# A change to a kernel

A Trainium2 kernel in Tile. Each change is traced through the code before it is run; then its result is given, and at the end why.

## The inputs

From the reference program:

~~~python
D_MODEL = 1024
BATCH = 1
SEQ = 512
DEPTH = 2
GRID_W = 64
CHUNK = 128
Q_BLOCK = 128
N_HEADS = 8
N_KV_HEADS = 2
HEAD_DIM = 64
GQA_GROUP = N_HEADS // N_KV_HEADS
ATTN_WIDTH = N_HEADS * HEAD_DIM
KV_WIDTH = N_KV_HEADS * HEAD_DIM
SG_HEADS = 8
SG_HEAD_DIM = 64
SG_WIDTH = SG_HEADS * SG_HEAD_DIM
MIX_WIDTH = ATTN_WIDTH + SG_WIDTH
IN_WIDTH = ATTN_WIDTH + 2 * KV_WIDTH + 2 * SG_WIDTH
D_FF = 2816
CONV_W = 3
ROPE_THETA = 10000.0
EPS = 1e-6
kernel_name = "hybrid_gmlp_gqa_axialrope_convffn"
_drawn_inputs = setup_inputs
def setup_inputs(seed: int = 0) -> dict:
    key = jax.random.key(seed)
    ks = jax.random.split(key, 17)
    f32 = jnp.float32
    nrm = lambda k, shape, scale: jax.random.normal(k, shape, f32) * scale
    gain = lambda k, shape: 1.0 + 0.05 * jax.random.normal(k, shape, f32)
    return {
        "x": jax.random.normal(ks[0], (BATCH, SEQ, D_MODEL), f32),
        "attn_norm_g": gain(ks[1], (DEPTH, D_MODEL)),
        "w_in": nrm(ks[2], (DEPTH, D_MODEL, IN_WIDTH), D_MODEL ** -0.5),
        "q_norm_g": gain(ks[3], (DEPTH, HEAD_DIM)),
        "k_norm_g": gain(ks[4], (DEPTH, HEAD_DIM)),
        "sg_norm_g": gain(ks[5], (DEPTH, SG_HEADS, SG_HEAD_DIM)),
        "sg_w": nrm(ks[6], (DEPTH, SG_HEADS, CHUNK, CHUNK), 0.5 * CHUNK ** -0.5),
        "sg_b": gain(ks[7], (DEPTH, SG_HEADS, CHUNK)),
        "attn_out_g": gain(ks[8], (DEPTH, ATTN_WIDTH)),
        "sg_out_g": gain(ks[9], (DEPTH, SG_WIDTH)),
        "w_o": nrm(ks[10], (DEPTH, MIX_WIDTH, D_MODEL), MIX_WIDTH ** -0.5),
        "ffn_norm_g": gain(ks[11], (DEPTH, D_MODEL)),
        "w_up": nrm(ks[12], (DEPTH, D_MODEL, 2 * D_FF), D_MODEL ** -0.5),
        "conv_w": nrm(ks[13], (DEPTH, CONV_W, 2 * D_FF), CONV_W ** -0.5),
        "conv_b": nrm(ks[14], (DEPTH, 2 * D_FF), 0.02),
        "w_down": nrm(ks[15], (DEPTH, D_FF, D_MODEL), D_FF ** -0.5),
    }
def setup_inputs(seed=0):
    import zlib
    import numpy as np
    out = dict(_drawn_inputs(seed))
    spreads = {}
    factors = {'sg_norm_g': 3.57, 'conv_b': 3.65}
    for name, (base, spread) in spreads.items():
        noise = np.random.default_rng([zlib.crc32(name.encode()), seed]).standard_normal(out[name].shape)
        drawn = base * np.exp(spread * noise) if base else spread * noise
        out[name] = __import__('jax').numpy.asarray(drawn.astype(out[name].dtype))
    for name, factor in factors.items():
        out[name] = (out[name] * factor).astype(out[name].dtype)
    return out
~~~

## The kernel

This version passes the check below.

~~~python
from contextlib import ExitStack
import numpy as np
import concourse.bass as bass
import concourse.tile as tile
from concourse import mybir
from concourse.masks import make_identity
from concourse._compat import with_exitstack
F32 = mybir.dt.float32
F32R = mybir.dt.float32r
I32 = mybir.dt.int32
AF = mybir.ActivationFunctionType
ALU = mybir.AluOpType
AX = mybir.AxisListType
P = 128
S = 512
D = 1024
KT = D // P
NT = S // P
DEPTH = 2
HD = 64
NH = 8
NKV = 2
DFF = 2816
NCT = DFF // P
EPS = 1e-6
GROUPS = [8, 8, 4, 2]
GCOLS = [256, 256, 512, 1024]
RAW_BUFS, SPL_BUFS, K8_BUFS, K2_BUFS = 4, 6, 8, 25
AHEAD_LOAD, AHEAD_SPLIT = 6, 3
PROG_AT = """
U00 U01 U02 U03 U10 U12 U13 U20 U11 K U21 Q0 U22 U23 Q1 U30 U31 U32 U33 G0
G1 G3 C00 C01 C02 C10 C11 C03 C12 G2 A0 C13 M0 M3 M1 M2 N0 N1 N3 N2
T00 T01 C20 T10 C23 C21 n A1 T13 L0 T02 T03 A2 C22 T11 T12 L1 L2 A3 B
C30 C32 C31 C33 L3 T20 O0 O1 T22 T23 T21 T30 D0 T31 R0 R1 R2 R3 O2 T32
Q2 T33 O3 S C40 D1 C41 C42 C43 C50 C51 C52 C53 S T40 T41 T42 T43 Q3 T50
T51 T52 T53 O4 C60 C61 C62 C63 C70 C72 O5 S C71 T60 C73 T61 T62 T63 S q0
q1 q2 T70 T71 T72 T73 O6 O7 P0 P1 q3 S S P2 P3 r S Z0 Z1 S
Z2 Z3 Z4 Z5 Z6 Z7
"""
PK_AN, PK_FN, PK_AO, PK_SO, PK_SB, PK_CW, PK_CB, PK_N = 0, 8, 16, 20, 24, 32, 32 + 3 * 2 * NCT, 32 + 4 * 2 * NCT
IN_W = {"vv": 512, "a1": 512, "u": 512, "a2": 256}
IN_K = {"vv": 2, "a1": 2, "u": 2, "a2": 4}
def ffn_order():
    order = []
    ng = len(GROUPS)
    for g in range(ng):
        lo = sum(GROUPS[:g])
        for j in range(lo, lo + GROUPS[g]):
            order.append(("up", j))
            if g > 0 and j == lo + 1 and g < ng - 1:
                order.append(("dn", g - 1))
    order.append(("dn", ng - 2))
    order.append(("dn", ng - 1))
    return order
def chunk_plan():
    plan = []
    for l in range(DEPTH):
        for nm in ("vv", "a1", "u", "a2"):
            plan += [((nm, l, i), IN_K[nm] * IN_W[nm]) for i in range(KT // IN_K[nm])]
            if nm == "a2":
                plan.append((("ws", l, 0), NH * P))
        for nm in ("so", "ao"):
            plan += [((nm, l, c, i), 1024) for c in range(2) for i in range(2)]
        for kind, i in ffn_order():
            if kind == "up":
                plan += [(("up", l, i, h), 1024) for h in range(2)]
            else:
                n, w = GROUPS[i], GCOLS[i]
                plan += [(("dn", l, i, q, h), n * w // 2) for q in range(D // w) for h in range(2)]
    return plan
PLAN = chunk_plan()
CH = 1024
class WStream:
    def __init__(self, nc, wdram, raw_pool, split_pool, ahead_load, ahead_split):
        self.nc, self.w = nc, wdram
        self.raw_pool, self.split_pool = raw_pool, split_pool
        self.al, self.as_ = ahead_load, ahead_split
        self.offs = []
        o = 0
        for _, n in PLAN:
            self.offs.append(o)
            o += n
        self.raw, self.spl = {}, {}
        self.loaded = self.split = self.pos = 0
    def chunk(self, i):
        o, n = self.offs[i] * P, PLAN[i][1]
        return self.w[o:o + n * P].rearrange("(p n) -> p n", p=P)
    def load_to(self, n):
        while self.loaded < min(n, len(PLAN)):
            i = self.loaded
            n_el = PLAN[i][1]
            t = self.raw_pool.tile([P, CH], F32, name="wraw")
            self.nc.sync.dma_start(out=t[:, 0:n_el], in_=self.chunk(i))
            self.raw[i] = t
            self.loaded += 1
    def split_to(self, n):
        nc = self.nc
        while self.split < min(n, len(PLAN)):
            i = self.split
            key, n_el = PLAN[i]
            raw = self.raw.pop(i)
            t = self.split_pool.tile([P, 2, CH], F32R, name="wspl")
            pieces = 2 if i == 0 or pool_lo(key) else 1
            st = n_el // pieces
            for a in range(0, n_el, st):
                e = slice(a, a + st)
                nc.scalar.activation(out=t[:, 0, e], in_=raw[:, e], func=AF.Copy)
                lo = nc.gpsimd if pool_lo(key) else nc.vector
                lo.tensor_tensor(out=t[:, 1, e], in0=raw[:, e], in1=t[:, 0, e].bitcast(F32), op=ALU.subtract)
            self.spl[i] = t
            self.split += 1
    def advance(self):
        self.load_to(self.pos + 1 + self.as_)
        self.split_to(self.pos + 1 + self.as_)
        self.load_to(self.pos + 1 + self.al)
    def next(self, key):
        i = self.pos
        assert PLAN[i][0] == key, (PLAN[i][0], key)
        self.advance()
        self.pos += 1
        return self.spl.pop(i)
def pool_lo(key):
    return key[0] in POOL_LO
ROPE_ENG = (0, 0)
WARM = 8
POOL_LO = ("u", "a2", "so", "ao")
@with_exitstack
def trunk_kernel(ctx: ExitStack, tc: tile.TileContext, xT, wts, pk, gq, rope, out):
    nc = tc.nc
    V, A, G, T = nc.vector, nc.scalar, nc.gpsimd, nc.tensor
    const = ctx.enter_context(tc.tile_pool(name="const", bufs=1))
    xp = ctx.enter_context(tc.tile_pool(name="xp", bufs=1))
    rawp = ctx.enter_context(tc.tile_pool(name="rawp", bufs=RAW_BUFS))
    splp = ctx.enter_context(tc.tile_pool(name="splp", bufs=SPL_BUFS))
    k8p = ctx.enter_context(tc.tile_pool(name="k8p", bufs=K8_BUFS))
    k2p = ctx.enter_context(tc.tile_pool(name="k2p", bufs=K2_BUFS))
    tiny = ctx.enter_context(tc.tile_pool(name="tiny", bufs=1))
    psp = ctx.enter_context(tc.tile_pool(name="psp", bufs=8, space=bass.MemoryType.PSUM))
    def k2(name="k2", dt=F32):
        return k2p.tile([P, 512], dt, tag="k2", name=name)
    def k8(name="k8", dt=F32):
        return k8p.tile([P, 4, 512], dt, tag="k8", name=name)
    def ps(name="ps"):
        return psp.tile([P, 512], F32, tag="ps", name=name)
    def tn(n, name, dt=F32):
        return tiny.tile([P, n], dt, tag=f"tiny_{name}_{n}", name=name)
    ones = const.tile([P, P], F32, name="ones")
    V.memset(ones, 1.0)
    ones_r = const.tile([P, P], F32R, name="ones_r")
    G.tensor_copy(out=ones_r, in_=ones)
    warm = const.tile([P, 1], F32, name="warm")
    V.memset(warm, 0.0)
    A.activation(out=warm, in_=warm, func=AF.Gelu_apprx_tanh)
    x_sb = [xp.tile([P, 512], F32, name=f"x{d}") for d in range(KT)]
    ws = WStream(nc, wts, rawp, splp, ahead_load=AHEAD_LOAD, ahead_split=AHEAD_SPLIT)
    pk0 = const.tile([P, KT], F32, name="pk0")
    nc.scalar.dma_start(out=pk0, in_=pk[:, 0, PK_AN:PK_AN + KT])
    n0 = PLAN[0][1]
    raw0 = rawp.tile([P, CH], F32, name="wraw")
    for i in range(2):
        nc.sync.dma_start(out=x_sb[i], in_=xT[:, i, :])
        nc.sync.dma_start(out=raw0[:, i * n0 // 2:(i + 1) * n0 // 2], in_=ws.chunk(0)[:, i * n0 // 2:(i + 1) * n0 // 2])
    ws.raw[0] = raw0
    ws.loaded = 1
    for i in range(1, 4):
        nc.sync.dma_start(out=x_sb[2 * i], in_=xT[:, 2 * i, :])
        nc.sync.dma_start(out=x_sb[2 * i + 1], in_=xT[:, 2 * i + 1, :])
        ws.load_to(i + 1)
    ident = const.tile([P, P], F32, name="ident")
    make_identity(nc, ident)
    wb = ps("warmup")
    for i in range(WARM):
        T.matmul(wb[:, 0:P], lhsT=ones, rhs=ones, start=True, stop=True)
    pk_sb = const.tile([P, DEPTH, PK_N], F32, name="pk_sb")
    nc.sync.dma_start(out=pk_sb, in_=pk)
    def rsqrt(v, y, n, name):
        t = tn(n, name + "t", I32)
        a = tn(n, name + "a")
        V.tensor_scalar(out=t, in0=v.bitcast(I32), scalar1=1, scalar2=None, op0=ALU.logical_shift_right)
        V.tensor_scalar(out=y.bitcast(I32), in0=t, scalar1=-1, scalar2=0x5F3759DF, op0=ALU.mult, op1=ALU.add)
        for _ in range(3):
            V.tensor_tensor(out=a, in0=y, in1=y, op=ALU.mult)
            V.scalar_tensor_tensor(out=a, in0=a, scalar=-0.5, in1=v, op0=ALU.mult, op1=ALU.mult)
            V.scalar_tensor_tensor(out=y, in0=a, scalar=1.5, in1=y, op0=ALU.add, op1=ALU.mult)
    def sq_accumulate(acc, src, first):
        if first:
            A.activation(out=acc, in_=src, func=AF.Square)
        else:
            sq = k2("sq")
            A.activation(out=sq, in_=src, func=AF.Square)
            G.tensor_tensor(out=acc, in0=acc, in1=sq, op=ALU.add)
    def row_rsqrt(acc, width, name):
        bank = ps()
        for b in range(NT):
            T.matmul(bank[:, b:b + 1], lhsT=acc[:, b * P:(b + 1) * P], rhs=ones[:, 0:1], start=(b == 0), stop=(b == NT - 1))
        v = tn(NT, name + "v")
        V.tensor_scalar(out=v, in0=bank[:, 0:NT], scalar1=1.0 / width, scalar2=EPS, op0=ALU.mult, op1=ALU.add)
        r = tn(NT, name + "r")
        rsqrt(v, r, NT, name)
        return r
    def row_broadcast(r):
        rh, rl = tn(NT, "rh", F32R), tn(NT, "rl")
        V.tensor_copy(out=rh, in_=r)
        V.tensor_tensor(out=rl, in0=r, in1=rh.bitcast(F32), op=ALU.subtract)
        bank = ps()
        for i, part in enumerate((rh.bitcast(F32), rl)):
            diag = k2("diag", F32R).rearrange("p (b j) -> p b j", b=NT)
            V.tensor_tensor(out=diag, in0=ident.unsqueeze(1).to_broadcast([P, NT, P]),
                            in1=part.unsqueeze(2).to_broadcast([P, NT, P]), op=ALU.mult)
            T.matmul(bank, lhsT=ones_r, rhs=diag, start=(i == 0), stop=(i == 1))
        rb = k2("rb")
        A.activation(out=rb, in_=bank, func=AF.Copy)
        return rb
    def split_x(d, gcol):
        hi, lo = k2("xh", F32R), k2("xl", F32R)
        A.activation(out=hi, in_=x_sb[d], func=AF.Copy, scale=gcol)
        V.scalar_tensor_tensor(out=lo, in0=x_sb[d], scalar=gcol, in1=hi.bitcast(F32), op0=ALU.mult, op1=ALU.subtract)
        return hi, lo
    def mm3(out, lh, ll, rh, rl, start, stop):
        T.matmul(out, lhsT=lh, rhs=rh, start=start, stop=False)
        T.matmul(out, lhsT=lh, rhs=rl, start=False, stop=False)
        T.matmul(out, lhsT=ll, rhs=rh, start=False, stop=stop)
    xs = [None] * KT
    sqacc = None
    for l in range(DEPTH):
        def col(o):
            return pk_sb[:, l, o:o + 1]
        if l == 0:
            sqacc = k2("sqacc")
            for d in range(KT):
                if d % 2 == 0 and d > 0:
                    ws.split_to(d // 2 + 1)
                xs[d] = split_x(d, pk0[:, d:d + 1])
                if d == 0:
                    ws.split_to(1)
                if d > 0:
                    sq_accumulate(sqacc, x_sb[d - 1], d == 1)
            sq_accumulate(sqacc, x_sb[KT - 1], False)
        gq_sb = const.tile([P, P], F32, name="gq_sb")
        tc.keep_in_program_order(nc.sync.dma_start(out=gq_sb, in_=gq[l, 0:P].partition_broadcast(P)))
        sgn_bc = k2("sgn")
        tc.keep_in_program_order(nc.sync.dma_start(out=sgn_bc, in_=gq[l, P:640].partition_broadcast(P)))
        rope_sb = k2("rope").rearrange("p (t b d) -> p t b d", t=2, b=NT)
        tc.keep_in_program_order(nc.sync.dma_start(out=rope_sb, in_=rope))
        tab = const.tile([P, 4, NT, HD], F32, name="tab")
        for i, (g0, c) in enumerate(((0, 1.0), (64, -0.125))):
            gsl = gq_sb[:, g0:g0 + HD]
            if c != 1.0:
                G.tensor_scalar(out=gsl, in0=gsl, scalar1=c, scalar2=1.0, op0=ALU.mult, op1=ALU.mult)
            G.tensor_tensor(out=tab[:, 2 * i], in0=rope_sb[:, 0], in1=gsl.unsqueeze(1).to_broadcast([P, NT, HD]), op=ALU.mult)
            for hf in range(2):
                for sw in range(2):
                    o, s_ = hf * 32 + sw * 16, hf * 32 + (1 - sw) * 16
                    G.tensor_tensor(out=tab[:, 2 * i + 1, :, o:o + 16], in0=rope_sb[:, 1, :, o:o + 16],
                                    in1=gsl[:, s_:s_ + 16].unsqueeze(1).to_broadcast([P, NT, 16]), op=ALU.mult)
        def in_group(nm, korder, hooks=None):
            width = IN_W[nm]
            banks = [ps(f"{nm}_{b}") for b in range(NT)]
            for c in range(4):
                w = ws.next((nm, l, c))
                wv = w[:, :, 0:2 * width].rearrange("p t (k n) -> p t k n", k=2)
                if korder:
                    seq = [(k, b) for k in range(2) for b in range(NT)]
                else:
                    seq = [(k, b) for b in range(NT) for k in range(2)]
                if korder and c == 0:
                    hi, lo = xs[0]
                    for lt, rt, first in ((hi, 0, True), (lo, 0, False), (hi, 1, False)):
                        for b in range(NT):
                            T.matmul(banks[b][:, 0:width], lhsT=lt[:, b * P:(b + 1) * P], rhs=wv[:, rt, 0], start=first, stop=False)
                    seq = seq[NT:]
                for k, b in seq:
                    kt = c * 2 + k
                    hi, lo = xs[kt]
                    sl = slice(b * P, (b + 1) * P)
                    mm3(banks[b][:, 0:width], hi[:, sl], lo[:, sl], wv[:, 0, k], wv[:, 1, k], kt == 0, kt == KT - 1)
                if hooks and c in hooks:
                    hooks[c]()
            return banks
        def qk_stat(ssq, bank, b, nh):
            sq = k2("sq")
            A.activation(out=sq[:, 0:nh * HD], in_=bank[:, 0:nh * HD], func=AF.Square)
            V.reduce_sum(out=ssq[:, b * nh:(b + 1) * nh], in_=sq[:, 0:nh * HD].rearrange("p (h d) -> p h d", h=nh), axis=AX.X)
        def qk_norm(ssq, banks, nh, name):
            s3 = ssq.rearrange("p (b h) -> p b h", b=NT)
            V.tensor_tensor(out=s3, in0=s3, in1=r2.unsqueeze(2).to_broadcast([P, NT, nh]), op=ALU.mult)
            V.tensor_scalar(out=ssq, in0=ssq, scalar1=1.0 / HD, scalar2=EPS, op0=ALU.mult, op1=ALU.add)
            f = tn(NT * nh, name + "f")
            rsqrt(ssq, f, NT * nh, name)
            f3 = f.rearrange("p (b h) -> p b h", b=NT)
            V.tensor_tensor(out=f3, in0=f3, in1=r.unsqueeze(2).to_broadcast([P, NT, nh]), op=ALU.mult)
            qn = k8("qn")
            for b in range(NT):
                V.tensor_tensor(out=qn[:, b, 0:nh * HD].rearrange("p (h d) -> p h d", h=nh),
                                in0=banks[b][:, 0:nh * HD].rearrange("p (h d) -> p h d", h=nh),
                                in1=f[:, b * nh:(b + 1) * nh].unsqueeze(2).to_broadcast([P, nh, HD]), op=ALU.mult)
            return qn
        def rope_pair(eng, qn, h0, ti):
            src = qn[:, :, h0 * HD:(h0 + 2) * HD].rearrange("p b (h d) -> p b h d", h=2)
            rot, tmp = k2("rot"), k2("rtmp")
            r4 = rot.rearrange("p (b h d) -> p b h d", b=NT, h=2)
            t4 = tmp.rearrange("p (b h d) -> p b h d", b=NT, h=2)
            eng.tensor_tensor(out=r4, in0=src, in1=tab[:, 2 * ti].unsqueeze(2).to_broadcast([P, NT, 2, HD]), op=ALU.mult)
            for hf in range(2):
                for sw in range(2):
                    o, s_ = hf * 32 + sw * 16, hf * 32 + (1 - sw) * 16
                    eng.tensor_tensor(out=t4[:, :, :, o:o + 16], in0=src[:, :, :, s_:s_ + 16],
                                      in1=tab[:, 2 * ti + 1, :, o:o + 16].unsqueeze(2).to_broadcast([P, NT, 2, 16]), op=ALU.mult)
            eng.tensor_tensor(out=rot, in0=rot, in1=tmp, op=ALU.add)
            return rot
        def transpose4(rot):
            bank = ps("tr")
            for b in range(NT):
                T.transpose(bank[:, b * P:(b + 1) * P], rot[:, b * P:(b + 1) * P], ident)
            return bank
        lohalf, hihalf = slice(0, 64), slice(64, 128)
        qt = [None, None]
        qs = [None] * NH
        def q_stacks(pi, bank):
            for par in range(2):
                h = 2 * pi + par
                if h % 4 == 0:
                    qt[h // 4] = k8("qs", F32R)
                a, o = (lohalf, hihalf) if par == 0 else (hihalf, lohalf)
                st = qt[h // 4][:, h % 4]
                A.activation(out=st[a], in_=bank[a], func=AF.Copy)
                V.tensor_tensor(out=st[o], in0=bank[a], in1=st[a].bitcast(F32), op=ALU.subtract)
                qs[h] = st
        def k_stacks(bank):
            kt_ = k8("kk", F32R)
            res = []
            for par in range(2):
                a, o = (lohalf, hihalf) if par == 0 else (hihalf, lohalf)
                kh, kl = kt_[:, 2 * par], kt_[:, 2 * par + 1]
                for d_ in (a, o):
                    A.activation(out=kh[d_], in_=bank[a], func=AF.Copy)
                    V.tensor_tensor(out=kl[d_], in0=bank[a], in1=kh[a].bitcast(F32), op=ALU.subtract)
                res.append((kh, kl))
            return res
        vvx, kk, rots = {}, [], {}
        def vv_stat():
            vvg = vvx["g"]
            ss = tn(NT * NH, "ssv")
            for b in range(NT):
                sq = k2("sq")
                A.activation(out=sq, in_=vvg[:, b], func=AF.Square)
                V.reduce_sum(out=ss[:, b * NH:(b + 1) * NH], in_=sq.rearrange("p (h d) -> p h d", h=NH), axis=AX.X)
            V.tensor_scalar(out=ss, in0=ss, scalar1=1.0 / HD, scalar2=EPS, op0=ALU.mult, op1=ALU.add)
            vvx["r"] = tn(NT * NH, "rsv")
            rsqrt(ss, vvx["r"], NT * NH, "sv")
            vvx["h"], vvx["l"] = k8("vh", F32R), k8("vl", F32R)
        def vv_norm(b):
            vvg, rs, vh, vl = vvx["g"], vvx["r"], vvx["h"], vvx["l"]
            V.tensor_tensor(out=vvg[:, b].rearrange("p (h d) -> p h d", h=NH), in0=vvg[:, b].rearrange("p (h d) -> p h d", h=NH),
                            in1=rs[:, b * NH:(b + 1) * NH].unsqueeze(2).to_broadcast([P, NH, HD]), op=ALU.mult)
            G.tensor_tensor(out=vvg[:, b], in0=vvg[:, b], in1=sgn_bc, op=ALU.mult)
            A.activation(out=vh[:, b], in_=vvg[:, b], func=AF.Copy)
            V.tensor_tensor(out=vl[:, b], in0=vvg[:, b], in1=vh[:, b].bitcast(F32), op=ALU.subtract)
        vb = in_group("vv", True)
        r = row_rsqrt(sqacc, D, "rx")
        r2 = tn(NT, "r2")
        V.tensor_tensor(out=r2, in0=r, in1=r, op=ALU.mult)
        vvx["g"] = k8("vvg")
        for b in range(NT):
            A.activation(out=vvx["g"][:, b], in_=vb[b], func=AF.Gelu_apprx_tanh, scale=r[:, b:b + 1])
        vv_stat()
        for b in range(NT):
            vv_norm(b)
        ab = in_group("a1", False)
        ssq1 = tn(NT * 6, "qass")
        for b in range(NT):
            qk_stat(ssq1, ab[b], b, 6)
        qn1 = qk_norm(ssq1, ab, 6, "qa")
        vs = const.tile([P, NKV, NT, P], F32R, name="vs")
        for b in range(NT):
            vsrc = ab[b][:, 384:512].rearrange("p (h d) -> p h d", h=NKV)
            A.activation(out=vs[:, :, b, 0:HD], in_=vsrc, func=AF.Copy, scale=r[:, b:b + 1])
            V.scalar_tensor_tensor(out=vs[:, :, b, HD:P], in0=vsrc, scalar=r[:, b:b + 1], in1=vs[:, :, b, 0:HD].bitcast(F32),
                                   op0=ALU.mult, op1=ALU.subtract)
        krot = rope_pair(V, qn1, 0, 1)
        rots[0] = rope_pair(G, qn1, 2, 0)
        rots[1] = rope_pair(V, qn1, 4, 0)
        wa2 = []
        ssq2 = tn(NT * 4, "qbss")
        cb = []
        def a2_unit(b):
            if b == 0:
                wa2.extend(ws.next(("a2", l, c)).rearrange("p t (k n) -> p t k n", k=4) for c in range(2))
            cb.append(ps("a2"))
            for kt in range(KT):
                hi, lo = xs[kt]
                sl = slice(b * P, (b + 1) * P)
                w = wa2[kt // 4]
                mm3(cb[b][:, 0:256], hi[:, sl], lo[:, sl], w[:, 0, kt % 4], w[:, 1, kt % 4], kt == 0, kt == KT - 1)
        def a2_chain():
            rots["qn"] = qk_norm(ssq2, cb, 4, "qb")
        def a2_rope(i):
            rots[2 + i] = rope_pair(V if ROPE_ENG[i] else G, rots["qn"], 2 * i, 0)
        def scores(h, b):
            kh, kl = kk[h // 4]
            if b == 0:
                pts[h] = ({}, tiny.tile([P, NT], F32, tag="m4", name="m4", bufs=3), tiny.tile([P, NT], F32, tag="sm", name="sm", bufs=3))
            pt, m4, sm = pts[h]
            bank = ps("sc")
            lt = qs[h][:, b * P:(b + 1) * P]
            T.matmul(bank, lhsT=lt, rhs=kh, start=True, stop=False)
            T.matmul(bank, lhsT=lt, rhs=kl, start=False, stop=True)
            V.tensor_reduce(out=m4[:, b:b + 1], in_=bank, axis=AX.X, op=ALU.min)
            p = k2("p")
            A.activation(out=p, in_=bank, func=AF.Exp, scale=-1.0, bias=m4[:, b:b + 1], accum_out=sm[:, b:b + 1])
            V.reciprocal(out=sm[:, b:b + 1], in_=sm[:, b:b + 1])
            G.tensor_scalar(out=p, in0=p, scalar1=sm[:, b:b + 1], scalar2=1.0, op0=ALU.mult, op1=ALU.mult)
            pt[b] = p
        ats = []
        att = [None]
        asq = [None]
        pair = []
        pts, pT = {}, {}
        def tr_p(h, s):
            if s == 0:
                pT[h] = (k8("ph", F32R), k8("pl", F32R))
            ph, pl = pT[h]
            pt = pts[h][0]
            bank = ps("pT")
            for b in range(NT):
                T.transpose(bank[:, b * P:(b + 1) * P], pt[b][:, s * P:(s + 1) * P], ident)
            A.activation(out=ph[:, s], in_=bank, func=AF.Copy)
            V.tensor_tensor(out=pl[:, s], in0=bank, in1=ph[:, s].bitcast(F32), op=ALU.subtract)
        def pv(h):
            ph, pl = pT.pop(h)
            bank = ps("pv")
            for s in range(NT):
                T.matmul(bank, lhsT=vs[:, h // 4, s], rhs=ph[:, s], start=(s == 0), stop=False)
            for s in range(NT):
                T.matmul(bank, lhsT=vs[:, h // 4, s], rhs=pl[:, s], start=False, stop=(s == NT - 1))
            if h % 2 == 0:
                pair.append(k2("att"))
            at = pair[-1]
            a, o = (lohalf, hihalf) if h % 2 == 0 else (hihalf, lohalf)
            A.activation(out=at[a], in_=bank[o], func=AF.Copy)
            V.tensor_tensor(out=at[a], in0=at[a], in1=bank[a], op=ALU.add)
        def pair_split(pi):
            at = pair[pi]
            if pi % 2 == 0:
                att[0] = k8("ats", F32R)
            hi, lo = att[0][:, 2 * (pi % 2)], att[0][:, 2 * (pi % 2) + 1]
            A.activation(out=hi, in_=at, func=AF.Copy, scale=col(PK_AO + pi))
            V.scalar_tensor_tensor(out=lo, in0=at, scalar=col(PK_AO + pi), in1=hi.bitcast(F32), op0=ALU.mult, op1=ALU.subtract)
            ats.append((hi, lo))
        def pair_square(pi):
            at = pair[pi]
            if pi == 0:
                asq[0] = k2("asq")
                A.activation(out=asq[0], in_=at, func=AF.Square)
            else:
                sq = k2("sq")
                A.activation(out=sq, in_=at, func=AF.Square)
                V.tensor_tensor(out=asq[0], in0=asq[0], in1=sq, op=ALU.add)
        sgx = {}
        def mix(hp):
            if hp == 0:
                sgx["w"] = ws.next(("ws", l, 0)).rearrange("p t (h q) -> p t h q", h=NH)
            w, sgo, vh, vl = sgx["w"], vvx["u"], vvx["h"], vvx["l"]
            bank = ps("mix")
            for j in range(2):
                h = 2 * hp + j
                hs = slice(h * HD, (h + 1) * HD)
                mm3(bank[:, j * 256:(j + 1) * 256], w[:, 0, h], w[:, 1, h], vh[:, :, hs], vl[:, :, hs], True, True)
            for j in range(2):
                h = 2 * hp + j
                hs = slice(h * HD, (h + 1) * HD)
                V.scalar_tensor_tensor(out=sgo[:, :, hs], in0=bank[:, j * 256:(j + 1) * 256].rearrange("p (c d) -> p c d", c=NT),
                                       scalar=col(PK_SB + h), in1=sgo[:, :, hs], op0=ALU.add, op1=ALU.mult)
        sss = tn(NT, "sss")
        def sg_square(b):
            sq = k2("sq")
            A.activation(out=sq, in_=vvx["u"][:, b], func=AF.Square, accum_out=sss[:, b:b + 1])
        def sg_norm():
            V.tensor_scalar(out=sss, in0=sss, scalar1=1.0 / 512, scalar2=EPS, op0=ALU.mult, op1=ALU.add)
            sgx["r"] = tn(NT, "rsg")
            rsqrt(sss, sgx["r"], NT, "sg")
        def sg_scale(b):
            sgo = vvx["u"]
            V.tensor_scalar(out=sgo[:, b], in0=sgo[:, b], scalar1=sgx["r"][:, b:b + 1], scalar2=None, op0=ALU.mult)
        sgs = []
        def sg_tr(f):
            bank = ps("sgt")
            for b in range(NT):
                T.transpose(bank[:, b * P:(b + 1) * P], vvx["u"][:, b, f * P:(f + 1) * P], ident)
            hi, lo = k2("sgh", F32R), k2("sgl", F32R)
            A.activation(out=hi, in_=bank, func=AF.Copy, scale=col(PK_SO + f))
            V.scalar_tensor_tensor(out=lo, in0=bank, scalar=col(PK_SO + f), in1=hi.bitcast(F32), op0=ALU.mult, op1=ALU.subtract)
            sgs.append((hi, lo))
        wo = {}
        def out_mm(kind, dt, src):
            c = dt // 4
            if (kind, c) not in wo:
                wo[kind, c] = [ws.next((kind, l, c, i)).rearrange("p t (k n) -> p t k n", k=2) for i in range(2)]
            bank = ps(kind)
            cs = slice((dt % 4) * P, (dt % 4 + 1) * P)
            for f in range(4):
                wv = wo[kind, c][f // 2]
                mm3(bank, wv[:, 0, f % 2, cs], wv[:, 1, f % 2, cs], src[f][0], src[f][1], f == 0, f == 3)
            return bank
        nsg = [0]
        def sg_out():
            dt = nsg[0]
            nsg[0] += 1
            bank = out_mm("so", dt, sgs)
            V.tensor_tensor(out=x_sb[dt], in0=x_sb[dt], in1=bank, op=ALU.add)
        ub, wu = {}, []
        def u_unit(c, b):
            if b == 0:
                wu.append(ws.next(("u", l, c)).rearrange("p t (k n) -> p t k n", k=2))
            if c == 0:
                ub[b] = ps("u")
            for k in range(2):
                kt = 2 * c + k
                hi, lo = xs[kt]
                sl = slice(b * P, (b + 1) * P)
                mm3(ub[b], hi[:, sl], lo[:, sl], wu[c][:, 0, k], wu[c][:, 1, k], kt == 0, kt == KT - 1)
        def u_evac(b):
            if b == 0:
                vvx["u"] = k8("u")
            A.activation(out=vvx["u"][:, b], in_=ub[b], func=AF.Gelu_apprx_tanh, scale=r[:, b:b + 1])
        newxs = [None] * KT
        def ao_out(dt):
            nonlocal sqacc
            bank = out_mm("ao", dt, ats)
            if dt == 0:
                sgx["rb"] = row_broadcast(sgx["ra"])
                sqacc = k2("sqacc")
            tm = k2("aot")
            V.tensor_tensor(out=tm, in0=bank, in1=sgx["rb"], op=ALU.mult)
            V.tensor_tensor(out=x_sb[dt], in0=x_sb[dt], in1=tm, op=ALU.add)
            newxs[dt] = split_x(dt, col(PK_FN + dt))
            sq_accumulate(sqacc, x_sb[dt], dt == 0)
        steps = {
            "U": u_unit, "G": u_evac, "Z": ao_out,
            "K": lambda: kk.extend(k_stacks(transpose4(krot))),
            "Q": lambda n: q_stacks(n, transpose4(rots[n])),
            "C": scores, "T": tr_p, "O": pv,
            "A": lambda n: (a2_unit(n), qk_stat(ssq2, cb[n], n, 4)),
            "B": a2_chain, "D": a2_rope,
            "M": mix, "N": sg_square, "n": sg_norm, "L": sg_scale, "R": sg_tr, "S": sg_out,
            "P": pair_split, "q": pair_square,
            "r": lambda: sgx.update(ra=row_rsqrt(asq[0], 512, "ra")),
            "b": lambda: sgx.update(rb=row_broadcast(sgx["ra"])),
        }
        def run(prog):
            for tok in prog.split():
                steps[tok[0]](*(int(c) for c in tok[1:]))
        run(PROG_AT)
        xs = newxs
        rb, rf, held = [None], [None], [None]
        gt = {}
        gpair = [None]
        def up(j):
            banks = [ps("upg"), ps("upv")]
            wv = [ws.next(("up", l, j, hf)).rearrange("p t (k n) -> p t k n", k=4) for hf in range(2)]
            seq = [(k, i) for k in range(KT) for i in range(2)] if j == 0 else [(k, i) for i in range(2) for k in range(KT)]
            for n, (k, i) in enumerate(seq):
                cs = slice(i * P, (i + 1) * P)
                mm3(banks[i], wv[k // 4][:, 0, k % 4, cs], wv[k // 4][:, 1, k % 4, cs], xs[k][0], xs[k][1], k == 0, k == KT - 1)
                if j == 1 and n == KT - 1:
                    rb[0] = row_broadcast(rf[0])
                    up_post(0, held[0])
            if j == 0:
                rf[0] = row_rsqrt(sqacc, D, "rf")
                held[0] = banks
            else:
                up_post(j, banks)
        def up_post(j, banks):
            t = []
            ht = k8("ht")
            for i in range(2):
                ct = i * NCT + j
                h = ht[:, i]
                V.tensor_tensor(out=h, in0=banks[i], in1=rb[0], op=ALU.mult)
                tt = ht[:, 2 + i]
                A.activation(out=tt, in_=h, func=AF.Identity, scale=col(PK_CW + 2 * NCT + ct), bias=col(PK_CB + ct))
                V.scalar_tensor_tensor(out=tt[:, 1:S], in0=h[:, 0:S - 1], scalar=col(PK_CW + ct), in1=tt[:, 1:S],
                                       op0=ALU.mult, op1=ALU.add)
                V.scalar_tensor_tensor(out=tt[:, 0:S - 1], in0=h[:, 1:S], scalar=col(PK_CW + 4 * NCT + ct), in1=tt[:, 0:S - 1],
                                       op0=ALU.mult, op1=ALU.add)
                t.append(tt)
            A.activation(out=t[0], in_=t[0], func=AF.Silu)
            V.tensor_tensor(out=t[0], in0=t[0], in1=t[1], op=ALU.mult)
            if j % 2 == 0:
                gpair[0] = k8("g", F32R)
            hi, lo = gpair[0][:, 2 * (j % 2)], gpair[0][:, 2 * (j % 2) + 1]
            A.activation(out=hi, in_=t[0], func=AF.Copy)
            V.tensor_tensor(out=lo, in0=t[0], in1=hi.bitcast(F32), op=ALU.subtract)
            gt[j] = (hi, lo)
        def down(g):
            nonlocal sqacc, xs
            n, w = GROUPS[g], GCOLS[g]
            c0 = sum(GROUPS[:g])
            last = g == len(GROUPS) - 1
            nxt = [None] * KT
            for q in range(D // w):
                wv = [ws.next(("dn", l, g, q, hf))[:, :, 0:n * w // 2].rearrange("p t (k n) -> p t k n", k=n // 2) for hf in range(2)]
                for i in range(w // P):
                    dt = q * (w // P) + i
                    cs = slice(i * P, (i + 1) * P)
                    bank = ps("dn")
                    for c in range(n):
                        hi, lo = gt[c0 + c]
                        wc = wv[c // (n // 2)]
                        ci = c % (n // 2)
                        mm3(bank, wc[:, 0, ci, cs], wc[:, 1, ci, cs], hi, lo, c == 0, c == n - 1)
                    if last and l == DEPTH - 1 and dt == KT - 1:
                        for hs, eng in ((slice(0, 256), nc.sync), (slice(256, 512), nc.scalar)):
                            V.tensor_tensor(out=x_sb[dt][:, hs], in0=x_sb[dt][:, hs], in1=bank[:, hs], op=ALU.add)
                            eng.dma_start(out=out[:, dt, hs], in_=x_sb[dt][:, hs])
                        continue
                    V.tensor_tensor(out=x_sb[dt], in0=x_sb[dt], in1=bank, op=ALU.add)
                    if last:
                        if l == DEPTH - 1:
                            nc.sync.dma_start(out=out[:, dt, :], in_=x_sb[dt])
                        else:
                            gc = pk_sb[:, l + 1, PK_AN + dt:PK_AN + dt + 1]
                            nxt[dt] = split_x(dt, gc)
                            if dt == 0:
                                sqacc = k2("sqacc")
                            sq_accumulate(sqacc, x_sb[dt], dt == 0)
            if last and l < DEPTH - 1:
                xs = nxt
        for kind, i in ffn_order():
            if kind == "up":
                up(i)
            else:
                down(i)
def host_arrays(x, attn_norm_g, w_in, q_norm_g, k_norm_g, sg_norm_g, sg_w, sg_b,
                attn_out_g, sg_out_g, w_o, ffn_norm_g, w_up, conv_w, conv_b, w_down):
    f32 = np.float32
    (x, attn_norm_g, w_in, q_norm_g, k_norm_g, sg_norm_g, sg_w, sg_b, attn_out_g, sg_out_g, w_o, ffn_norm_g, w_up,
     conv_w, conv_b, w_down) = [np.asarray(a) for a in (
         x, attn_norm_g, w_in, q_norm_g, k_norm_g, sg_norm_g, sg_w, sg_b, attn_out_g, sg_out_g, w_o, ffn_norm_g, w_up,
         conv_w, conv_b, w_down)]
    xT = np.ascontiguousarray(x[0].T.reshape(KT, P, S).transpose(1, 0, 2))
    def blk(w):
        k, n = w.shape
        return w.reshape(k // P, P, n).transpose(1, 0, 2).reshape(P, -1)
    cols = {}
    for l in range(DEPTH):
        w = w_in[l]
        cols["a1", l] = np.concatenate([w[:, 512:640], w[:, 0:256], w[:, 640:768]], axis=1)
        cols["a2", l] = w[:, 256:512]
        cols["vv", l] = w[:, 1280:1792]
        cols["u", l] = w[:, 768:1280]
    wsT = sg_w.transpose(0, 3, 1, 2).reshape(DEPTH, P, NH * P)
    parts = []
    for key, n_el in PLAN:
        kind, l = key[0], key[1]
        if kind in IN_W:
            a = blk(cols[kind, l][key[2] * IN_K[kind] * P:(key[2] + 1) * IN_K[kind] * P])
        elif kind == "ws":
            a = wsT[l]
        elif kind in ("so", "ao"):
            r0 = (512 if kind == "so" else 0) + key[3] * 256
            a = blk(w_o[l][r0:r0 + 256, key[2] * 512:(key[2] + 1) * 512])
        elif kind == "up":
            j, hf = key[2], key[3]
            rows = w_up[l][hf * 512:(hf + 1) * 512]
            a = blk(np.concatenate([rows[:, j * P:(j + 1) * P], rows[:, DFF + j * P:DFF + (j + 1) * P]], axis=1))
        else:
            g, q, hf = key[2], key[3], key[4]
            n, w = GROUPS[g], GCOLS[g]
            r0 = (sum(GROUPS[:g]) + hf * (n // 2)) * P
            a = blk(w_down[l][r0:r0 + n // 2 * P, q * w:(q + 1) * w])
        assert a.shape == (P, n_el)
        parts.append(a.reshape(-1))
    wts = np.concatenate(parts)
    def cols_of(v):
        return v.reshape(-1, P).T
    pk = np.stack([np.concatenate(
        [cols_of(attn_norm_g[l]), cols_of(ffn_norm_g[l]), cols_of(attn_out_g[l]), cols_of(sg_out_g[l]), sg_b[l].T]
        + [cols_of(conv_w[l][t]) for t in range(3)] + [cols_of(conv_b[l])], axis=1) for l in range(DEPTH)], axis=1)
    gq = np.concatenate([q_norm_g, k_norm_g, sg_norm_g.reshape(DEPTH, -1)], axis=1)
    t = np.arange(S)
    inv = (f32(1.0) / np.power(f32(10000.0), np.arange(0, 32, 2, dtype=f32) / f32(32))).astype(f32)
    ang = [((t // 64).astype(f32)[:, None] * inv).astype(f32), ((t % 64).astype(f32)[:, None] * inv).astype(f32)]
    c = np.concatenate([np.cos(ang[0]), np.cos(ang[0]), np.cos(ang[1]), np.cos(ang[1])], axis=1)
    s = np.concatenate([-np.sin(ang[0]), np.sin(ang[0]), -np.sin(ang[1]), np.sin(ang[1])], axis=1)
    rope = np.stack([a.astype(f32).reshape(NT, P, HD).transpose(1, 0, 2) for a in (c, s)], axis=1)
    return {k: np.ascontiguousarray(v) for k, v in
            dict(xT=xT, wts=wts, pk=pk, gq=gq, rope=rope).items()}
_INS = ["xT", "wts", "pk", "gq", "rope"]
def build(arrays):
    import concourse.bacc as _bacc
    nc = _bacc.Bacc("TRN2", target_bir_lowering=False, num_devices=1)
    args = [nc.dram_tensor(f"in_{n}", arrays[n].shape, mybir.dt.from_np(arrays[n].dtype), kind="ExternalInput").ap()
            for n in _INS]
    args.append(nc.dram_tensor("out_y", (P, KT, S), F32, kind="ExternalOutput").ap())
    with tile.TileContext(nc) as tc:
        trunk_kernel(tc, *args)
    return nc
def kernel(**inputs):
    from concourse.bass_utils import run_bass_kernel_spmd as _run
    arrays = host_arrays(**inputs)
    nc = build(arrays)
    r = _run(nc, [{f"in_{n}": arrays[n] for n in _INS}], core_ids=[0])
    y = r.results[0]["out_y"]
    return np.ascontiguousarray(y.transpose(2, 1, 0).reshape(1, S, D))
~~~

## The check

Each version is built for the chip and then run in the instruction-level simulator with its race detector on. The run must end, and the outputs must be finite and agree with the reference within bounds. A version can fail by a data race, a semaphore race, a deadlock, NaN or inf, wrong values, a read of memory that it has not written, or a refusal by the build. The simulator fills memory that was never written with NaN and refuses most reads of bytes that still belong to an earlier tile. Tile gives a tile its slot at its first write; tiles of one tag take their slots in the order in which the code first writes them, while other ready work may be reordered; a deadlock over slots is found when the kernel is built. The race detector takes semaphore waits and drains, with what follows from them, as order. Queue order serves between TensorE's matmuls and transposes, except in the row-tile case below; on another engine it does not order a compute instruction's write after an earlier compute instruction's read, whatever the distance. It also counts as data races, when nothing orders them, two engines on one PSUM bank and 32-partition quadrant, reads included; two matmuls from different row tiles of one tiling mode into one bank and quadrant; and two Pool instructions in which different Q7 cores both read or both write the same 16 partitions, the cores being counted from each operand's start partition. A wait on an engine's compute instruction covers its earlier compute instructions. Most reads of SBUF or PSUM bytes last written under another tensor's name are refused, padding included.

## Change 1, to the kernel above

~~~diff
--- before.py
+++ after.py
@@ -25,7 +25,7 @@
 EPS = 1e-6
 GROUPS = [8, 8, 4, 2]
 GCOLS = [256, 256, 512, 1024]
-RAW_BUFS, SPL_BUFS, K8_BUFS, K2_BUFS = 4, 6, 8, 25
+RAW_BUFS, SPL_BUFS, K8_BUFS, K2_BUFS = 5, 6, 8, 23
 AHEAD_LOAD, AHEAD_SPLIT = 6, 3
 PROG_AT = """
 U00 U01 U02 U03 U10 U12 U13 U20 U11 K U21 Q0 U22 U23 Q1 U30 U31 U32 U33 G0
@@ -100,12 +100,16 @@
             key, n_el = PLAN[i]
             raw = self.raw.pop(i)
             t = self.split_pool.tile([P, 2, CH], F32R, name="wspl")
-            pieces = 2 if i == 0 or pool_lo(key) else 1
+            pieces = 2 if i == 0 else 1
             st = n_el // pieces
             for a in range(0, n_el, st):
                 e = slice(a, a + st)
                 nc.scalar.activation(out=t[:, 0, e], in_=raw[:, e], func=AF.Copy)
-                lo = nc.gpsimd if pool_lo(key) else nc.vector
+                if key[0] in DMA_LO:
+                    nc.scalar.activation(out=t[:, 1, e], in_=raw[:, e], func=AF.Copy, scale=-1.0)
+                    nc.gpsimd.dma_start(out=t[:, 1, e].bitcast(F32), in_=raw[:, e], accum_op=ALU.add)
+                    continue
+                lo = nc.gpsimd if key[0] in POOL_LO else nc.vector
                 lo.tensor_tensor(out=t[:, 1, e], in0=raw[:, e], in1=t[:, 0, e].bitcast(F32), op=ALU.subtract)
             self.spl[i] = t
             self.split += 1
@@ -119,11 +123,10 @@
         self.advance()
         self.pos += 1
         return self.spl.pop(i)
-def pool_lo(key):
-    return key[0] in POOL_LO
 ROPE_ENG = (0, 0)
 WARM = 8
-POOL_LO = ("u", "a2", "so", "ao")
+POOL_LO = ()
+DMA_LO = ("a1", "u", "a2", "ws", "so", "ao", "up", "dn")
 @with_exitstack
 def trunk_kernel(ctx: ExitStack, tc: tile.TileContext, xT, wts, pk, gq, rope, out):
     nc = tc.nc
~~~

### Trace

1. The hunks in order.
   - Constants: `RAW_BUFS` goes 4 to 5 and `K2_BUFS` 25 to 23. The tags `wraw` and `k2` are touched.
   - `split_to`: `pieces` is 2 only for chunk 0. For kinds in `DMA_LO`, the low half `t[:, 1, e]` is written by an ACT copy with scale -1, then by a Pool-issued accumulating DMA from `raw`.
   - `pool_lo` goes away, `POOL_LO` is empty, and `DMA_LO` names every kind but `vv`.

2. Space. `wraw` grows by 128 × 0 + 1 slot of 1024 × 4 = 4096 bytes per partition. `k2` shrinks by 2 × 512 × 4 = 4096 bytes. The net change is 0, so the space is unchanged.

3. Is the accumulating DMA legal? The Trainium skill (DMA: Bandwidth & Descriptors) ties accumulate to GpSimd issue, and `nc.gpsimd.dma_start` is that. Both sides are float32 after `.bitcast(F32)`, so there is no cast. Both are SBUF, with 128 partitions in dim 0 and a contiguous last dim. Whether the builder demands that the last writer of a float32r matmul operand be typed float32r is not settled by the printed lines. This stays open as a minor doubt.

4. Is the value right? ACT writes -round(raw), then the DMA adds raw, giving raw - hi. That is the old low part. `t[:, 0, e]` is still the rounded copy. Numerically this holds.

5. Is the order right? The ACT write and the DMA touch the same bytes of `t`, and the DMA reads `raw`. Tile tracks both tiles, so the DMA waits on ACT, the matmuls wait on the DMA's full count, and the reload of the `wraw` slot waits on the DMA's read. No other accumulate touches those bytes. The skill's warning about an accumulate beside another access is met by these waits.

6. `wraw` occupancy. `advance` loads to pos+4, splits to pos+4, then loads to pos+7, so 3 loaded chunks are unsplit. Five slots cover this. At the start, chunks 0 to 3 are loaded, which is 4.

7. `pool_lo` has no remaining use. The new test reads `key[0] in POOL_LO`, and both tuples are module globals. This is closed.

8. Does `k2` with 23 slots still suffice? At the start of layer 0, `xs` holds 8 × 2 = 16 tiles, then `sqacc`, `sgn`, `rope` and one `sq` make 20. After `row_rsqrt`, `tab` and `vv_norm`, only the 16 remain. `krot`, `rots[0]` and `rots[1]` make 19 with an `rtmp` on top, 20 again. `K`, `Q0` and `Q1` free the three. This phase fits.

9. In `PROG_AT`, how long do the 16 live? `a2_unit(b)` loops `for kt in range(KT): hi, lo = xs[kt]` for every b, and A3 comes after T03. So until A3 only 23 - 16 = 7 slots serve everything else; before, there were 9.

10. First writes of `k2` after that, in code order, are the `p` tiles of C00 C01 C02 C10 C11 C03 C12, which is seven, then the `sq` of A0, the `p` of C13, the `sq` of N0 N1 N3 N2, then C20, C23, C21. A `p` of head 0 is read by all of T00 to T03 (`pt[b][:, s * P:(s + 1) * P]`), so none is freed before T03. A `p` of head 1 needs T10 to T13, and each of those reads `pt[3]`, written by C13. With seven slots full, the `sq` of A0 waits for T03, and C13's `p` waits behind it.

11. Other ready work may go ahead, so can T02 and T03 run first? Their data are ready: head 0 has all four `p`, and `k8` holds `vh`, `vl`, `u`, `qs`, `kk`, `ph`, `pl`, 7 of 8. They need a `ps` bank each, taken in code order. The banks after C12:
   - A0: `cb[0]`, held until `a2_chain` at B. Held 1.
   - C13: its `Exp` cannot write `p`, so the bank stays. Held 2.
   - M0 M3 M1 M2: evacuated by Vector into `sgo` with no `k2`. Freed.
   - T00, T01: copied to `ph`, `pl`. Freed.
   - C20: `p` blocked. Held 3.
   - T10: its first transpose reads C10's `p` and takes the bank; the fourth needs C13's. Held 4.
   - C23, C21: held 5 and 6.
   - A1: `cb[1]`, held until B. Held 7.
   - T13: the same as T10. Held 8.
   - T02: a ninth bank, with `psp` at `bufs=8`.

12. So T02 waits for a bank. The only ones that could free are C13, C20, T10, C23, C21 and T13, and these wait for a `k2` slot. The `cb` banks wait for `qk_norm` at B, which needs A0's `sq`, also a `k2` slot. The `k2` slots wait for T03, which comes after T02 in bank order. The ring is closed.

13. Does the same count contradict the passing code? With 9 free slots, the seven `p`, A0's `sq` and C13's `p` fit, `sq` is freed, the N squares pass through that slot one by one, and C20 takes it. T10 and T13 then complete. Only `cb[0]`, C23, C21 and `cb[1]` hold banks when T02 comes, so four are free and T03 releases head 0. The count agrees with 25 passing.

14. Could anything give back a slot in the 23 case? `sqacc` is next rewritten at Z0, and `att`, `sgh` and `asq` are written later than T03. The 16 `xs` cannot be freed, as A1 to A3 read them, and the `sq` of A1 to A3 queue behind A0's. Nothing gives one back.

15. Weighing. The DMA route appears ordered and numerically equal, with a leftover doubt over a typing rule for float32r operands. The slot ring between `k2` and `ps` follows from code order alone, on every schedule, in layer 0. The forecast is that the build's scheduling finds a deadlock over slots.

Verdict before the run: it deadlocks (chance of passing: 5 in 100).

### Result

The version deadlocked.

~~~text
DeadlockException: Deadlock detected!
Tile sq_867 (needed by I-868, InstActivation from kernel.py::285) is waiting for a slot of tag 'k2' of pool 'k2p' (bufs=23); all of that tag's slots are held by p_775, p_783, p_791, p_801, p_809, p_817, p_825, xh_130, xh_139, xh_147, xh_154, xh_164, xh_171, xh_181, xh_188, xl_131, xl_140, xl_148, xl_155, xl_165, xl_172, xl_182, xl_189.
Tile wspl_1347 (needed by I-1348, InstActivation from kernel.py::107) is waiting for a slot of tag 'wspl' (without tag= or offset=, a tile's tag is its name) of pool 'splp' (bufs=6); all of that tag's slots are held by wspl_1341, wspl_642, wspl_666, wspl_830, wspl_836, wspl_878.
Tile pT_1030 (needed by I-1031, InstMatmult from kernel.py::429) is waiting for a slot of tag 'ps' of pool 'psp' (bufs=8); all of that tag's slots are held by a2_842, a2_994, pT_1022, pT_956, sc_870, sc_946, sc_963, sc_971.
Tile wraw_1754 (needed by I-1755, InstDMACopy from kernel.py::93) is waiting for a slot of tag 'wraw' (without tag= or offset=, a tile's tag is its name) of pool 'rawp' (bufs=5); all of that tag's slots are held by wraw_1345, wraw_1351, wraw_1748, wraw_840, wraw_882.
If the tiles on a line above must be live at the same time, raise bufs= for their tag or give some of them another tag.
  line 705, in kernel: nc = build(arrays)
  line 699, in build: with tile.TileContext(nc) as tc:
~~~

## Trying a fix

Steps 9 to 12 found it: `k2` (bufs=23) is held by seven `p` and sixteen `xh`/`xl`, `sq_867` waits, and `pT_1030` lacks one of eight `ps` banks. `K2_BUFS` must return to 25; SBUF is nearly full, so the extra `wraw` slot pays for it.

~~~diff
--- before.py
+++ after.py
@@ -26,5 +26,5 @@
 GROUPS = [8, 8, 4, 2]
 GCOLS = [256, 256, 512, 1024]
-RAW_BUFS, SPL_BUFS, K8_BUFS, K2_BUFS = 5, 6, 8, 23
+RAW_BUFS, SPL_BUFS, K8_BUFS, K2_BUFS = 4, 6, 8, 25
 AHEAD_LOAD, AHEAD_SPLIT = 6, 3
 PROG_AT = """
~~~

With nine free `k2` slots, the seven `p`, the `sq` of A0 and the `p` of C13 fit, so T10, T13, T02 and T03 can run. Four `wraw` slots cover three unsplit chunks, and the space equals that of the passing version. The DMA route stays. Hidden until now is whether a float32r matmul accepts a low half last written by a DMA through `.bitcast(F32)`; that is the main risk. Chance of passing: 66 in 100.

The patched version passed the check.

The run confirms that the slot ring is gone, and that the builder and the simulator accept the DMA route for the low halves; the patched version was not run on a chip. The patch cures the fault and adds no ordering. It gives up the fifth `wraw` slot, and with it the room for one more raw weight chunk. `RAW_BUFS` and `K2_BUFS` were changed together, so no run shows that five `wraw` slots beside 25 `k2` slots would fail to fit. Nor is it shown that `K2_BUFS` must return to 25. With 24, A0's `sq` takes the eighth free slot and gives it up to C13's `p`. T10 and T13 can then complete, and T02 finds a bank. No run tried 24, and later phases were not counted for it.

## Why change 1 failed

The deciding rule comes from the check's text: tiles of one tag are first written in code order. A later stage can pass one that holds a bank while it waits for a `k2` slot, but only while banks remain, and the stages between them in the code take their banks first. Once such stages hold all eight, T02 waits although its data are ready. Before the change, the slots above 23 protected these lines: A0's `sq` had a slot and C13's `p` could be written, so C13, T10 and T13 gave back their banks and head 0 reached its last transpose before the banks ran out.

On a chip. The build stops while the instructions are being ordered, so no program exists and nothing reaches a chip.

The trace in hindsight. The forecast was right. Steps 10 to 12 decided it. Step 11 is false in one count: "`k8` holds `vh`, `vl`, `u`, `qs`, `kk`, `ph`, `pl`, 7 of 8". M0 to M3 are the last readers of `vh` and `vl`, and the same step lets them run, so 5 are needed at T02. The ring does not depend on it. Step 3's doubt about a DMA as last writer of a float32r operand is not settled by the deadlock. The patched version keeps that DMA and passes, so the builder accepts it and its values agree within the bounds. Step 13's account of 25 slots fits that pass.

To carry over. When a change lowers `bufs` of a tag shared by long-lived operands and short scratch, subtract the tiles live across the tightest phase, then walk first writes in code order and count the PSUM banks held by stages waiting for a slot, up to the stage that would free one.
